# A change to a kernel

A Trainium2 kernel in raw Bass. Each change is traced through the code before it is run; then its result is given, and at the end why.

## The inputs

From the reference program:

~~~python
D_MODEL = 1024
BATCH = 1
SEQ = 2048
DEPTH = 1
DEC_BATCH = 8
DEC_SEQ = 8
PAST_LEN = 16384
PAGE_SIZE = 128
MIX_WIDTH = D_MODEL
CONV_DIM = MIX_WIDTH // 2
CONV_GROUPS = 8
CONV_W = 3
HGRN_DIM = MIX_WIDTH - CONV_DIM
HGRN_HEAD_DIM = 128
HGRN_HEADS = HGRN_DIM // HGRN_HEAD_DIM
HGRN_CHUNK = 64
IN_PROJ_DIM = 3 * CONV_DIM + 4 * HGRN_DIM
N_GROUPS = 4
EXPERTS_PER_GROUP = 8
N_EXPERTS = N_GROUPS * EXPERTS_PER_GROUP
TOP_K = 2
D_EXPERT = D_MODEL // 4
MOE_BLOCK = 128
LN_EPS = 1e-5
RMS_EPS = 1e-6
DEEPNORM_ALPHA = (2 * DEPTH) ** 0.25
DEEPNORM_BETA = (8 * DEPTH) ** -0.25
kernel_name = "hymba_conv_hgrn2_hmoe_deepnorm_step"
_drawn_inputs = setup_inputs
def setup_inputs(seed: int = 0) -> dict:
    key = jax.random.key(seed)
    ks = jax.random.split(key, 20)
    f32 = jnp.float32
    nrm = lambda k, shape, s: jax.random.normal(k, shape, f32) * s
    return {
        "x_prompt": nrm(ks[0], (BATCH, SEQ, D_MODEL), 1.0),
        "x_sample": nrm(ks[1], (DEC_BATCH, DEC_SEQ, D_MODEL), 1.0),
        "state_conv": nrm(ks[2], (DEPTH, DEC_BATCH, CONV_W - 1, CONV_DIM), 1.0),
        "state_hgrn": nrm(ks[3], (DEPTH, DEC_BATCH, HGRN_HEADS, HGRN_HEAD_DIM, HGRN_HEAD_DIM), 0.5),
        "c_prompt": nrm(ks[4], (BATCH, D_MODEL), 1.0),
        "c_sample": nrm(ks[5], (DEC_BATCH, D_MODEL), 1.0),
        "hgrn_lb_logits": nrm(ks[6], (DEPTH, HGRN_DIM), 0.5),
        "w_mod": nrm(ks[7], (DEPTH, D_MODEL, 6 * D_MODEL), 0.5 * D_MODEL ** -0.5),
        "b_mod": nrm(ks[8], (DEPTH, 6 * D_MODEL), 0.02),
        "w_in": nrm(ks[9], (DEPTH, D_MODEL, IN_PROJ_DIM), D_MODEL ** -0.5),
        "conv_w": nrm(ks[10], (DEPTH, CONV_W, CONV_DIM), CONV_W ** -0.5),
        "gnorm_w": 1.0 + nrm(ks[11], (DEPTH, HGRN_HEAD_DIM), 0.02),
        "w_out": nrm(ks[12], (DEPTH, MIX_WIDTH, D_MODEL), DEEPNORM_BETA * MIX_WIDTH ** -0.5),
        "ln_g": 1.0 + nrm(ks[13], (DEPTH, 2, D_MODEL), 0.02),
        "ln_b": nrm(ks[14], (DEPTH, 2, D_MODEL), 0.02),
        "w_router_group": nrm(ks[15], (DEPTH, D_MODEL, N_GROUPS), D_MODEL ** -0.5),
        "w_router_expert": nrm(ks[16], (DEPTH, D_MODEL, N_EXPERTS), D_MODEL ** -0.5),
        "w_e_gate": nrm(ks[17], (DEPTH, N_EXPERTS, D_MODEL, D_EXPERT), D_MODEL ** -0.5),
        "w_e_up": nrm(ks[18], (DEPTH, N_EXPERTS, D_MODEL, D_EXPERT), D_MODEL ** -0.5),
        "w_e_down": nrm(ks[19], (DEPTH, N_EXPERTS, D_EXPERT, D_MODEL), DEEPNORM_BETA * D_EXPERT ** -0.5),
    }
def setup_inputs(seed=0):
    import zlib
    import numpy as np
    out = dict(_drawn_inputs(seed))
    spreads = {}
    factors = {'state_hgrn': 6.848, 'gnorm_w': 112.337, 'state_conv': 4.267}
    for name, (base, spread) in spreads.items():
        noise = np.random.default_rng([zlib.crc32(name.encode()), seed]).standard_normal(out[name].shape)
        drawn = base * np.exp(spread * noise) if base else spread * noise
        out[name] = __import__('jax').numpy.asarray(drawn.astype(out[name].dtype))
    for name, factor in factors.items():
        out[name] = (out[name] * factor).astype(out[name].dtype)
    return out
~~~

## The kernel

This version passes the check below. Parts that the changes do not touch are left out, as marked.

~~~python
import math
from contextlib import ExitStack
import numpy as np
import concourse.bass as bass
from concourse import mybir
P = 128
D = 1024
KT = D // P
SEQ = 2048
DEC_B = 8
DEC_L = 8
NSAMP = DEC_B * DEC_L
# ... lines 13 to 27 left out
NE = 32
# ... lines 29 to 57 left out
def wait_apart(eng, sem, value, tick):
    eng.wait_ge(sem, value)
    eng.sem_inc(tick, 1)
# ... lines 61 to 72 left out
        sem = lambda name: ctx.enter_context(nc.semaphore(name))
# ... lines 74 to 283 left out
        sem = lambda name: ctx.enter_context(nc.semaphore(name))
# ... lines 285 to 1026 left out
def output_programs(nc, io, keep, scr, ctx, octx):
# ... lines 1028 to 1030 left out
    ident, neg_half, R = keep["ident"], keep["neg_half"], keep["R"]
    logits = R["logits"]
    BATCH = ((0, 4), (4, 8), (8, 12), (12, 16), (16, TILES))
    T = TILES
    LAST = T - 1
    sb = lambda name, shape, dt=F32: octx.enter_context(nc.sbuf_tensor(name, shape, dt))
    ps = lambda name, shape: octx.enter_context(nc.psum_tensor(name, shape, F32))
    sem = lambda name: ctx.enter_context(nc.semaphore(name))
# ... lines 1039 to 1060 left out
    rstd = sb("rstd", [P, 1])
# ... lines 1062 to 1075 left out
        sem(n) for n in ("prod2", "pm_read", "z_rdy", "var_rdy", "rs_rdy", "x1_rdy", "u2_rdy"))
# ... lines 1077 to 1081 left out
        sem(n) for n in ("gd_rdy", "gs_rdy", "dm_rdy", "w_rdy", "mm_rdy", "rk_rdy", "dest_rdy", "sc_out"))
# ... lines 1083 to 1087 left out
    def rows_of(t):
        return NSAMP if t == LAST else P
    def sync(sp):
# ... lines 1091 to 1130 left out
        for s in range(2):
            n_out = 16 * (LAST // 2 + (1 - s))
# ... lines 1133 to 1195 left out
    def gpsimd(pool):
# ... lines 1197 to 1199 left out
        pool.memset(logits[:, LAST, :], 0.0)
# ... lines 1201 to 1216 left out
        pool.memset(R["valid"][NSAMP:P, LAST:T], 0.0)
# ... lines 1218 to 1225 left out
        def root(t):
            n = rows_of(t)
            pool.wait_ge(var_rdy, t + 1)
            pool.tensor_tensor(rstd[0:n, :], ve[0:n, :], neg_half[0:n, 0:1], ALU.pow).then_inc(rs_rdy, 1)
# ... lines 1230 to 1242 left out
        for t in range(T):
            root(t)
            if t < LAST:
# ... lines 1246 to 1259 left out
    def tensor(pe):
# ... lines 1261 to 1307 left out
        for t in range(2, T):
# ... lines 1309 to 1315 left out
            if 3 < t < LAST:
# ... lines 1317 to 1320 left out
            for k in range(KT // 2, KT):
                if k == KT - 1 and 3 < t < LAST:
# ... lines 1323 to 1327 left out
            elif 3 < t < LAST:
                fold_halves(t - 3)
        for t in range(LAST - 3, T):
# ... lines 1331 to 1335 left out
    def vector(dve):
# ... lines 1337 to 1343 left out
        def residual(t):
# ... lines 1345 to 1347 left out
            if t == LAST:
# ... lines 1349 to 1360 left out
        def norm(t):
# ... lines 1362 to 1368 left out
            dve.scalar_tensor_tensor(x1[0:n, s, :], z[0:n, :], rstd[0:n, :], ln1[0:n, 1, :], ALU.mult, ALU.add).then_inc(x1_rdy, 1)
        def modulate_last():
            n, s, u = NSAMP, LAST % 2, u2s[LAST % UR]
            dve.wait_ge(u2_out[LAST % UR], 16 * (LAST // UR))
            dve.wait_ge(uT_ps, LAST - UR + 1)
# ... lines 1374 to 1421 left out
            dve.wait_ge(lg_sb, b)
            pick_groups(dve, R, a, b, gd_rdy)
            pick_first(dve, R, a, b)
            pick_second(dve, R, a, b, dm_rdy, mm_rdy)
            place_rows(dve, R, rk, a, b, gs_rdy, w_rdy, rk_rdy, i, dest_rdy)
    return {"sync": sync, "scalar": scalar, "gpsimd": gpsimd, "tensor": tensor, "vector": vector}
def gate_up_w(buf, s):
    return buf[:, bass.ds(s, 1), 0:KT * 2 * DE].rearrange("p a (k f) -> p (a k) f", k=KT // 2)
def load_gate_up(eng, io, keep, e, s):
    eng.dma_start(gate_up_w(keep["gu_raw"], s), io["w_e_gu"][bass.ds(e, 1)].rearrange("e k p f -> p (e k) f")).then_inc(keep["wgu_in"], 16)
def w_slot(buf, s, lo, hi):
    return buf[:, bass.ds(s, 1), lo:hi].rearrange("p a w -> p (a w)")
def split_high(act, keep, e, a, s, r):
    lo, hi = a * KT * DE, (a + 1) * KT * DE
    act.activation(w_slot(keep["gu_hi"], s, lo, hi), w_slot(keep["gu_raw"], r, lo, hi), ACT.Copy).then_inc(keep["gu_h"], 1)
def split_low(dve, keep, e, a, s, r):
    lo, hi = a * KT * DE, (a + 1) * KT * DE
    dve.wait_ge(keep["gu_h"], 2 * e + (a + 1))
    dve.tensor_tensor(w_slot(keep["gu_lo"], s, lo, hi), w_slot(keep["gu_raw"], r, lo, hi),
                      w_slot(keep["gu_hi"], s, lo, hi).bitcast(F32), ALU.subtract).then_inc(keep["gu_l"], 1)
X_GU, X_DN = 2 * KT * DE // D, DE // P
XKEPT = RAW * X_GU + (RAW - 1) * X_DN
def x1_slot(keep, t):
    i = t % XKEPT
    buf, per = (keep["gu_raw"], X_GU) if i < RAW * X_GU else (keep["dn_w"], X_DN)
    i -= 0 if i < RAW * X_GU else RAW * X_GU
    return buf[:, (NE - RAW + i // per) % RAW, (i % per) * D:(i % per + 1) * D]
def load_x1(eng, keep, scr, t, n):
    eng.dma_start(x1_slot(keep, t)[0:n, :], scr["x1"][t * P:t * P + n, :]).then_inc(keep["x1_in"][t % XKEPT], 16)
def load_down(eng, io, keep, e, s):
    eng.dma_start(keep["dn_w"][:, bass.ds(s, 1), :].rearrange("p a (k n) -> p (a k) n", k=DE // P),
                  io["w_e_down"][0, bass.ds(e, 1)].rearrange("e (k p) n -> p (e k) n", p=P)).then_inc(keep["wd_in"], 16)
def expert_phase(nc, io, keep, scr, outs, ectx, output):
    R = keep["R"]
    T = TILES
    ident, blk_tab, exp_tab = keep["ident"], keep["blk_tab"], keep["exp_tab"]
    gu_hi, gu_lo, dn_w, gu_l = keep["gu_hi"], keep["gu_lo"], keep["dn_w"], keep["gu_l"]
    wgu_in, wd_in = keep["wgu_in"], keep["wd_in"]
    KD = DE // P
    GU = 2 * DE
    WG = KT * GU
    AHEAD = 4
    RING = 8
    MAXB = 2 * TILES + NE
    with ExitStack() as ctx:
        sb = lambda name, shape, dt=F32: ectx.enter_context(nc.sbuf_tensor(name, shape, dt))
        ps = lambda name, shape: ectx.enter_context(nc.psum_tensor(name, shape, F32))
        sem = lambda name: ctx.enter_context(nc.semaphore(name))
        xg = sb("xg", [P, 2, D])
        x_hi = sb("x_hi", [P, 2, KT * P], F32R)
        x_lo = sb("x_lo", [P, 2, KT * P], F32R)
        gsig = sb("gsig", [P, DE])
        gsil = sb("gsil", [P, DE])
        hh = sb("hh", [P, DE])
        hhT = sb("hhT", [P, KD, P])
        y_sb = sb("y_sb", [P, 2, D])
        ids_ring = sb("ids_ring", [P, RING, 4], I32)
        ids_now = sb("ids_now", [P, 4], I32)
        ids_cur = sb("ids_cur", [P, 2, 4], I32)
        ecap, pidx, base = R["ecap"], R["pidx"], R["base"]
        cnt = sb("cnt", [P, NE])
        cnt_i = sb("cnt_i", [P, NE], I32)
        nb_i = sb("nb_i", [P, NE], I32)
        nb = sb("nb", [P, NE])
        cum = sb("cum", [P, 2, NE])
        cmp_, cmp2 = sb("cmp_", [P, NE]), sb("cmp2", [P, NE])
        eg, gst = sb("eg", [P, 1]), sb("gst", [P, 1])
        odd = sb("odd", [1, 1], I32)
        tab_f = sb("tab_f", [P, 2])
        rk = ps("rk_last", [P, 512])
        g2_in, ln_in = sem("g2_in"), sem("ln2_in")
        dest_rdy, sc_out = keep["dest_rdy"], keep["sc_out"]
        tab_rdy, tab_ps, tab_sb = sem("tab_rdy"), sem("tab_ps"), sem("tab_sb")
        ph = ps("ph", [P, 2, 512])
        px = ps("pxe", [P, 1024])
        pht = ps("pht", [P, 512])
        py = ps("py", [P, 1024])
        ids_in, xg_in, y_out = sem("ids_in"), sem("xg_in"), sem("y2_out")
        xT_ps, x_h, x_l = sem("xTe_ps"), sem("xe_h"), sem("xe_l")
        gu, sig, h_rdy = sem("gu_done"), sem("sig_done"), sem("h_rdy")
# ... lines 1502 to 1507 stand in the diff
        def blocks_before(eng, e):
            return eng.value_load(exp_tab[0:1, bass.ds(e, 1)], min_val=0, max_val=MAXB)
        def expert_loop(eng, split_gu, block_work):
            def expert(e, gu_next, final=False):
                first = blocks_before(eng, e)
                last = eng.snap(eng.value_load(exp_tab[0:1, bass.ds(e + 1, 1)], min_val=1, max_val=MAXB) - 1)
                with eng.If_lt(eng.to_reg(first), eng.to_reg(last)):
                    with eng.Fori(first, last) as g:
                        block_work(g, None)
                if gu_next is not None:
                    split_gu(gu_next, 0, last)
                block_work(last, gu_next, final)
            with eng.Fori(0, NE - 2) as e:
                expert(e, e + 2)
            expert(NE - 2, None)
            expert(NE - 1, None, True)
        ectx.close()
        combine = combine_programs(nc, keep, scr, outs, ctx)
        with nc.Block() as block:
            @block.sync
            def _(sp):
                def gate_up(e, s):
                    if not (isinstance(e, int) and e < RAW):
                        wait_apart(sp, gu_l, 2 * (e - RAW) + 2, tick)
                    wait_apart(sp, wgu_in, 16 * e, tick)
                    load_gate_up(sp, io, keep, e, s)
                def down(e, s):
                    if not (isinstance(e, int) and e < RAW):
                        wait_apart(sp, dn, blocks_before(sp, e - (RAW - 1)) + 1, tick)
                    wait_apart(sp, wd_in, 16 * e, tick)
                    load_down(sp, io, keep, e, s)
                output["sync"](sp)
                for e in range(RAW):
                    if e:
                        sp.wait_ge(xg_in, 16)
                        for landed in (wgu_in, wd_in):
                            sp.wait_ge(landed, 16 * e)
                    load_gate_up(sp, io, keep, e, e)
                    load_down(sp, io, keep, e, e)
                sp.dma_start(keep["ln2"][:, 0, :], row_bcast(io["ln_g"][0, 1], P)).then_inc(ln_in, 16)
                sp.dma_start(keep["ln2"][:, 1, :], row_bcast(io["ln_b"][0, 1], P)).then_inc(ln_in, 16)
                sp.dma_start(keep["gate_p"][:, :], row_bcast(scr["mod"][0, 3 * D:4 * D], P)).then_inc(g2_in, 16)
                for b in range(DEC_B):
                    sp.dma_start(keep["gate_s"][b * DEC_L:(b + 1) * DEC_L, :],
                                 row_bcast(scr["mod"][b + 1, 3 * D:4 * D], DEC_L)).then_inc(g2_in, 16)
                sp.wait_ge(g2_in, 16 * (1 + DEC_B))
                sp.wait_ge(ln_in, 32)
                sp.wait_ge(tab_sb, 1)
                sp.wait_ge(xg_in, 32)
                gate_up(3, 0)
                with sp.Fori(4, NE) as e:
                    gate_up(e, sp.snap(e % RAW))
                    down(e - 1, sp.snap((e - 1) % RAW))
                down(NE - 1, (NE - 1) % RAW)
                for t in range(RAW * X_GU):
                    sp.wait_ge(gu_l, 2 * (NE - RAW + t // X_GU) + 2)
                    load_x1(sp, keep, scr, t, P)
                for i in range(RAW - 1):
                    wait_apart(sp, dn, blocks_before(sp, NE - RAW + i + 1) + 1, tick)
                    for t in range(RAW * X_GU + i * X_DN, RAW * X_GU + (i + 1) * X_DN):
                        load_x1(sp, keep, scr, t, P)
                lead = blocks_before(sp, NE + 1)
                wait_apart(sp, y_out, 16 * lead + 32, tick)
                wait_apart(sp, ids_in, 16 * lead + 16 * (AHEAD + 1), tick)
                wait_apart(sp, xg_in, 16 * lead + 16 * AHEAD, tick)
                combine["sync"](sp)
            @block.gpsimd
            def _(pool):
                def place(buf, i):
                    return buf[:, bass.ds(i, 1), :].rearrange("p a c -> p (a c)")
                def fetch_ids(b, at_ring):
                    at = pool.value_load(blk_tab[0:1, bass.ds(P + b, 1)], min_val=0, max_val=(NE + 1) * (CAP // P) - 1)
                    pool.dma_start(place(ids_ring, at_ring), scr["list"][bass.ds(at * P, P), :]).then_inc(ids_in, 16)
                def gather(b, at_ring, half):
                    pool.tensor_copy(ids_now[:, :], place(ids_ring, at_ring)).then_inc(kept, 1)
                    wait_apart(pool, kept, b, tick)
                    pool.indirect_dma_start(xg[:, half, :], None, scr["u2"],
                                            bass.IndirectOffsetOnAxis(ap=ids_now[:, 0:1], axis=0)).then_inc(xg_in, 16)
                output["gpsimd"](pool)
                for n in range(2):
                    pool.wait_ge(keep["x1_out"][n], 16 * (T // 2 + (1 - n)))
                for n, stored in enumerate(keep["u2_out"]):
                    pool.wait_ge(stored, 16 * len(range(n, T, len(keep["u2_out"]))))
                pool.wait_ge(sc_out, 16 * 2 * T)
                pool.dma_start(ids_ring[:, 0, :], scr["list"][0:P, :]).then_inc(ids_in, 16)
# ... lines 1593 to 1598 stand in the diff
                for b in range(1, AHEAD):
                    pool.wait_ge(ids_in, 16 * b + 16)
                    fetch_ids(b + 1, b + 1)
                    pool.wait_ge(xg_in, 16 * b)
                    if b >= 2:
                        pool.wait_ge(xT_ps, b - 1)
                    gather(b, b, b % 2)
                def block(g, half):
                    prefetch(g, half)
                    store_rows(g, half)
                def prefetch(g, half):
                    ahead = g + AHEAD
                    wait_apart(pool, ids_in, 16 * ahead + 16, tick)
                    fetch_ids(ahead + 1, (ahead + 1) % RING)
# ... lines 1613 to 1623 stand in the diff
                block(1, 1)
                with pool.Fori(2, lead, 2) as g:
# ... lines 1626 to 1632 stand in the diff
                combine["gpsimd"](pool)
            @block.scalar
            def _(act):
                def split_gu(e, a, last=None):
                    if a == 0:
                        act.wait_ge(wgu_in, 16 * e + 16)
                    if last is not None:
                        act.wait_ge(gu, last + 1)
                    split_high(act, keep, e, a, act.snap(e % 2), act.snap(e % RAW))
                def x_evac(b, half):
                    act.wait_ge(xT_ps, b + 1)
                    act.activation(x_hi[:, bass.ds(half, 1), :].rearrange("p a w -> p (a w)"), px[:, :], ACT.Copy).then_inc(x_h, 1)
                def sigmoid(b, half):
                    act.wait_ge(gu, b + 1)
                    act.activation(gsig[:, :], bank(half, 0, DE), ACT.Sigmoid).then_inc(sig, 1)
                def block_work(g, gu_next, final=False):
                    now, nxt = act.snap(g % 2), act.snap((g + 1) % 2)
                    if not final:
                        act.wait_ge(hT, g + 1)
                        act.activation(hhT[:, :, :], pht[:, 0:KD * P].rearrange("p (k t) -> p k t", k=KD), ACT.Copy).then_inc(hT_sb, 1)
                        x_evac(g + 2, now)
                        sigmoid(g + 1, nxt)
                    if gu_next is not None:
                        split_gu(gu_next, 1)
                    act.wait_ge(dn, g + 2)
                    act.wait_ge(cur, g + 1)
                    act.activation(y_sb[:, bass.ds(now, 1), :].rearrange("p a d -> p (a d)"), py[:, :], ACT.Copy,
                                   scale=ids_cur[:, bass.ds(now, 1), 2:3].rearrange("p a c -> p (a c)").bitcast(F32)).then_inc(y_rdy, 1)
                output["scalar"](act)
                def split_first(e):
                    act.wait_ge(wgu_in, 16 * e + 16)
                    for a in range(2):
                        split_high(act, keep, e, a, e, e)
                split_first(0)
                act.sem_inc(y_rdy, 1)
                x_evac(0, 0)
                x_evac(1, 1)
                sigmoid(0, 0)
                split_first(1)
                act.wait_ge(tab_sb, 1)
                expert_loop(act, split_gu, block_work)
                combine["scalar"](act)
            @block.vector
            def _(dve):
                def split_gu(e, a, last=None):
                    split_low(dve, keep, e, a, dve.snap(e % 2), dve.snap(e % RAW))
                def x_evac(b, half):
                    dve.wait_ge(x_h, b + 1)
                    dve.tensor_tensor(x_lo[:, bass.ds(half, 1), :].rearrange("p a w -> p (a w)"), px[:, :],
                                      x_hi[:, bass.ds(half, 1), :].rearrange("p a w -> p (a w)").bitcast(F32), ALU.subtract).then_inc(x_l, 1)
                def gate(b, half):
                    dve.wait_ge(sig, b + 1)
                    dve.tensor_tensor(gsil[:, :], bank(half, 0, DE), gsig[:, :], ALU.mult)
                    dve.drain()
                    dve.tensor_tensor(hh[:, :], bank(half, DE, GU), gsil[:, :], ALU.mult).then_inc(h_rdy, 1)
                def block_work(g, gu_next, final=False):
                    if not final:
                        x_evac(g + 2, dve.snap(g % 2))
                        gate(g + 1, dve.snap((g + 1) % 2))
                    else:
                        dve.wait_ge(hT, g + 1)
                        dve.tensor_copy(hhT[:, :, :], pht[:, 0:KD * P].rearrange("p (k t) -> p k t", k=KD)).then_inc(hT_sb, 1)
                    if gu_next is not None:
                        split_gu(gu_next, 1)
                output["vector"](dve)
                dve.tensor_tensor(cnt[:, :], base[:, T, :], ecap[:, :], ALU.subtract)
                dve.drain()
                dve.tensor_scalar(cnt[:, :], cnt[:, :], float(P - 1), None, ALU.add)
                dve.drain()
                dve.tensor_copy(cnt_i[:, :], cnt[:, :])
                dve.drain()
                dve.tensor_scalar(nb_i[:, :], cnt_i[:, :], 7, None, ALU.logical_shift_right)
                dve.drain()
                dve.tensor_copy(nb[:, :], nb_i[:, :])
                dve.drain()
                dve.tensor_scalar(nb[:, :], nb[:, :], 1.0, None, ALU.max)
                dve.drain()
                dve.tensor_copy(cum[:, 0, :], nb[:, :])
                dve.drain()
                src = 0
                step = 1
                while step < NE:
                    dve.tensor_copy(cum[:, 1 - src, 0:step], cum[:, src, 0:step])
                    dve.tensor_tensor(cum[:, 1 - src, step:NE], cum[:, src, step:NE], cum[:, src, 0:NE - step], ALU.add)
                    dve.drain()
                    src, step = 1 - src, step * 2
                dve.tensor_scalar(cmp_[:, :], cum[:, src, :], pidx[:, :], None, ALU.is_le)
                dve.drain()
                dve.tensor_reduce(eg[:, :], cmp_[:, :], axis=AX.X, op=ALU.add)
                dve.tensor_tensor(cmp2[:, :], cmp_[:, :], nb[:, :], ALU.mult)
                dve.drain()
                dve.tensor_reduce(gst[:, :], cmp2[:, :], axis=AX.X, op=ALU.add)
                dve.tensor_scalar(tab_f[:, 0:1], eg[:, :], float(NE - 1), None, ALU.min)
                dve.drain()
                dve.tensor_tensor(gst[:, :], pidx[:, :], gst[:, :], ALU.subtract)
                dve.tensor_scalar(eg[:, :], eg[:, :], float(CAP // P), None, ALU.mult)
                dve.drain()
                dve.tensor_tensor(tab_f[:, 1:2], eg[:, :], gst[:, :], ALU.add)
                dve.drain().then_inc(tab_rdy, 1)
                dve.memset(exp_tab[:, 0:1], 0)
                dve.tensor_copy(exp_tab[:, 1:NE + 1], cum[0:1, src, :])
                dve.tensor_scalar(exp_tab[:, NE + 1:NE + 2], cum[0:1, src, NE - 1:NE], -2.0, None, ALU.add)
                dve.drain()
                dve.tensor_scalar(odd[:, :], exp_tab[:, NE:NE + 1], 1, None, ALU.bitwise_and)
                dve.drain()
                dve.tensor_tensor(exp_tab[:, NE:NE + 1], exp_tab[:, NE:NE + 1], odd[:, :], ALU.add)
                dve.tensor_tensor(exp_tab[:, NE + 1:NE + 2], exp_tab[:, NE + 1:NE + 2], odd[:, :], ALU.add)
# ... lines 1740 to 1745 stand in the diff
                x_evac(1, 1)
                gate(0, 0)
                for a in range(2):
                    split_low(dve, keep, 1, a, 1, 1)
                dve.wait_ge(tab_sb, 1)
                expert_loop(dve, split_gu, block_work)
                combine["vector"](dve)
            @block.tensor
            def _(pe):
                def expert_of(b):
                    return pe.value_load(blk_tab[0:1, bass.ds(b, 1)], min_val=0, max_val=NE - 1)
                def transposes(b, half):
                    pe.wait_ge(xg_in, 16 * b + 16)
                    if not (isinstance(b, int) and b == 0):
                        pe.wait_ge(x_l, b)
                    for k in range(KT):
                        last = pe.transpose(px[:, k * P:(k + 1) * P], xg[:, half, k * P:(k + 1) * P], ident[:, :])
                    last.then_inc(xT_ps, 1)
                def gate_up(b, e, s, half, mid):
                    pe.wait_ge(gu_l, 2 * e + 1)
                    pe.wait_ge(x_l, b + 1)
                    for k in range(KT):
                        if k == KT // 2:
                            mid()
                            pe.wait_ge(gu_l, 2 * e + 2)
                        for m, (x, w) in enumerate(((x_hi, gu_hi), (x_hi, gu_lo), (x_lo, gu_hi))):
                            last = pe.matmul(ph[:, half, :], x[:, half, k * P:(k + 1) * P], w_slot(w, s, k * GU, (k + 1) * GU),
                                             start=(k == 0 and m == 0), stop=(k == KT - 1 and m == 2))
                    last.then_inc(gu, 1)
                output["tensor"](pe)
                pe.wait_ge(dest_rdy, 5)
                pe.wait_ge(tab_rdy, 1)
                for c in range(2):
                    last = pe.matmul(rk[0:1, c * P:(c + 1) * P], tab_f[:, c:c + 1], ident[:, :], start=True, stop=True)
                last.then_inc(tab_ps, 1)
                pe.sem_inc(dn, 1)
                transposes(0, 0)
                gate_up(0, 0, 0, 0, lambda: transposes(1, 1))
                pe.wait_ge(tab_sb, 1)
                lead = blocks_before(pe, NE + 1)
                def hidden_transposes(g):
                    pe.wait_ge(h_rdy, g + 1)
                    for k in range(KD):
                        last = pe.transpose(pht[:, k * P:(k + 1) * P], hh[:, k * P:(k + 1) * P], ident[:, :])
                    last.then_inc(hT, 1)
                def down(g, s_down, e_now):
                    pe.wait_ge(hT_sb, g + 1)
                    pe.wait_ge(wd_in, 16 * e_now + 16)
                    pe.wait_ge(y_rdy, g + 1)
                    for k in range(KD):
                        for hf in range(2):
                            at = k * D + hf * 512
                            last = pe.matmul(py[:, hf * 512:(hf + 1) * 512], hhT[:, k, :], w_slot(dn_w, s_down, at, at + 512),
                                             start=(k == 0), stop=(k == KD - 1))
                    last.then_inc(dn, 1)
                def block_step(g, half):
                    e_now, e_next = expert_of(g), expert_of(g + 1)
                    s_down, s_next = pe.snap(e_now % RAW), pe.snap(e_next % 2)
                    def between():
                        hidden_transposes(g)
                        transposes(g + 2, half)
                    gate_up(g + 1, e_next, s_next, 1 - half, between)
                    down(g, s_down, e_now)
                def last_step(g):
                    e_now = expert_of(g)
                    s_down = pe.snap(e_now % RAW)
                    hidden_transposes(g)
                    down(g, s_down, e_now)
                with pe.Fori(0, lead, 2) as g:
                    block_step(g, 0)
                    block_step(pe.snap(g + 1), 1)
                block_step(lead, 0)
                last_step(pe.snap(lead + 1))
                combine["tensor"](pe)
def combine_programs(nc, keep, scr, outs, ctx):
    T = TILES
    LAST = T - 1
    R = 8
    sb = lambda name, shape, dt=F32: ctx.enter_context(nc.sbuf_tensor(name, shape, dt))
    ps = lambda name, shape: ctx.enter_context(nc.psum_tensor(name, shape, F32))
    sem = lambda name: ctx.enter_context(nc.semaphore(name))
    gate_p, gate_s, ln2, x1_in = keep["gate_p"], keep["gate_s"], keep["ln2"], keep["x1_in"]
# ... lines 1828 to 1830 left out
    zg = sb("zg4", [P, 2, D])
# ... lines 1832 to 1834 left out
    rstd = sb("rstd4", [P, 3])
    off = sb("off4", [P, 3])
    nmean = sb("nmean4", [P, 3])
# ... lines 1838 to 1842 left out
    ysum, weighed, z_rdy, mean_rdy, var_rdy, off_rdy, zn_rdy, zg_rdy, o_rdy, fin_rdy = (
        sem(n + "4") for n in ("ysum", "weighed", "z_rdy", "mean_rdy", "var_rdy", "off_rdy", "zn_rdy", "zg_rdy", "o_rdy", "fin_rdy"))
    op, os_ = outs[0][0], outs[1].rearrange("b l d -> (b l) d")
    def rows_of(t):
        return NSAMP if t == LAST else P
    def sync(sp):
# ... lines 1849 to 1853 left out
        def store(t):
            n = rows_of(t)
            if t == LAST:
                sp.wait_ge(fin_rdy, 1)
            else:
                sp.wait_ge(o_rdy, t + 1)
# ... lines 1860 to 1863 left out
            if t + R < T:
                load_y(t + R)
            if t + XKEPT < T:
                sp.wait_ge(z_rdy, t + 1)
                load_x1(sp, keep, scr, t + XKEPT, rows_of(t + XKEPT))
            store(t)
        for s in range(4):
            sp.wait_ge(o_out[s], 16 * len(range(s, T, 4)))
    def scalar(act):
        def spread(t):
            n, h = rows_of(t), t % 3
            act.wait_ge(z_rdy, t + 1)
            act.activation(sq[0:n, :], z[0:n, h, :], ACT.Square, bias=total[0:n, h:h + 1], scale=-float(D), accum_out=square[0:n, h:h + 1])
            act.drain().then_inc(var_rdy, 1)
        def centre(t):
            n, h = rows_of(t), t % 3
            act.wait_ge(off_rdy, t + 1)
            if t:
                act.wait_ge(zg_rdy, t)
            act.activation(ps_n[0:n, :], z[0:n, h, :], ACT.Identity, bias=off[0:n, h:h + 1], scale=rstd[0:n, h:h + 1]).then_inc(zn_rdy, 1)
        for t in range(T):
            spread(t)
            if t:
                centre(t - 1)
    def gpsimd(pool):
        def root(t):
            n, h = rows_of(t), t % 3
            pool.wait_ge(z_rdy, t + 1)
            pool.tensor_scalar(nmean[0:n, h:h + 1], total[0:n, h:h + 1], -1.0 / D, None, ALU.mult).then_inc(mean_rdy, 1)
            pool.wait_ge(var_rdy, t + 1)
            pool.tensor_scalar(ve[0:n, h:h + 1], square[0:n, h:h + 1], float(D) ** -3, LN_EPS, ALU.mult, ALU.add)
            pool.drain()
            pool.tensor_tensor(rstd[0:n, h:h + 1], ve[0:n, h:h + 1], keep["neg_half"][0:n, 0:1], ALU.pow)
            pool.drain()
            if t == LAST:
                pool.sem_inc(off_rdy, 1)
            else:
                pool.tensor_tensor(off[0:n, h:h + 1], nmean[0:n, h:h + 1], rstd[0:n, h:h + 1], ALU.mult).then_inc(off_rdy, 1)
        def shift(t):
            n = rows_of(t)
            pool.wait_ge(zg_rdy, t + 1)
            if t >= 4:
                pool.wait_ge(o_out[t % 4], 16 * (t // 4))
            pool.tensor_tensor(o[0:n, t % 4, :], zg[0:n, t % 2, :], ln2[0:n, 1, :], ALU.add).then_inc(o_rdy, 1)
        for t in range(T):
            root(t)
            if t >= 2:
                shift(t - 2)
        shift(LAST - 1)
    def tensor(pe):
        for t in range(T):
            n, s = rows_of(t), t % R
            pe.wait_ge(in_[s], 16 * (t // R) + 16)
            if t >= 2:
                pe.wait_ge(weighed, t - 1)
            for k in range(2):
                for hf in range(2):
                    last = pe.matmul(ps_y[t % 2][0:n, hf * 512:(hf + 1) * 512], keep["ident"][0:n, 0:n],
                                     y2[0:n, s, k, hf * 512:(hf + 1) * 512], start=(k == 0), stop=(k == 1))
            last.then_inc(ysum, 1)
    def vector(dve):
        def weigh(t):
            n = rows_of(t)
            dve.wait_ge(ysum, t + 1)
            dve.tensor_tensor(ps_w[0:n, :], ps_y[t % 2][0:n, :], (gate_s if n < P else gate_p)[0:n, :], ALU.mult).then_inc(weighed, 1)
        def measure(t):
            n, h = rows_of(t), t % 3
            if t >= 3:
                dve.wait_ge(zn_rdy, t - 2)
            dve.wait_ge(x1_in[t % XKEPT], 16 * (t // XKEPT) + 16)
            dve.scalar_tensor_tensor(z[0:n, h, :], x1_slot(keep, t)[0:n, :], ALPHA, ps_w[0:n, :], ALU.mult, ALU.add,
                                     accum_out=total[0:n, h:h + 1])
            dve.drain().then_inc(z_rdy, 1)
        def scale(t):
            n = rows_of(t)
            dve.wait_ge(zn_rdy, t + 1)
            if t >= 2:
                dve.wait_ge(o_rdy, t - 1)
            dve.tensor_tensor(zg[0:n, t % 2, :], ps_n[0:n, :], ln2[0:n, 0, :], ALU.mult).then_inc(zg_rdy, 1)
        def finish(t):
# ... lines 1944 to 1953 stand in the diff
            measure(t)
# ... lines 1955 to 1961 stand in the diff
    T, BT = TILES, 4
    R = {n: sb(n, [P, BT]) for n in ("gmax", "gsum", "psel", "gidx", "m1", "m2", "e1", "dm", "w1", "w2")}
    R.update({n: sb(n, [P, BT, NG]) for n in ("gd", "gs1", "gs2", "gr", "ge", "gq")})
    R.update({n: sb(n, [P, BT, NE]) for n in ("lem", "lem2", "eq1", "oh1", "oh2", "posf", "tmp", "mm")})
    R.update({
        "logits": sb("logits", [P, T, NG + NE]),
        "valid": sb("valid", [P, T]),
        "base": sb("base", [P, T + 1, NE]),
        "dest_f": sb("dest_f", [P, T, 2]),
        "dest": sb("dest", [P, T, 2], I32),
        "rows": sb("rows", [P, T, 2, 4], I32),
        "cj_g": sb("cj_g", [P, NG]),
        "cj_e": sb("cj_e", [P, NE]),
        "ecap": sb("ecap", [P, NE]),
        "pidx": sb("pidx", [P, 1]),
    })
    return R
def over_tiles(ap, a, b, n):
    return ap[:, 0:b - a].rearrange("p (t a) -> p t a", a=1).broadcast_to([P, b - a, n])
def same_tiles(ap, a, b, n):
    return ap[:, :].rearrange("p (a j) -> p a j", a=1).broadcast_to([P, b - a, n])
def pick_groups(dve, R, a, b, gd_rdy):
    t = slice(0, b - a)
    lg, le = R["logits"][:, a:b, 0:NG], R["logits"][:, a:b, NG:NG + NE]
    gd, gq, ge, tmp, lem = R["gd"][:, t, :], R["gq"][:, t, :], R["ge"][:, t, :], R["tmp"][:, t, :], R["lem"][:, t, :]
    dve.tensor_reduce(R["gmax"][:, t], lg, axis=AX.X, op=ALU.max)
    dve.drain()
    dve.tensor_tensor(gd, lg, over_tiles(R["gmax"], a, b, NG), ALU.subtract)
    dve.drain().then_inc(gd_rdy, 1)
    dve.tensor_scalar(gq, gd, 0.0, None, ALU.is_equal)
    dve.drain()
    dve.tensor_tensor(ge, gq, same_tiles(R["cj_g"], a, b, NG), ALU.mult)
    dve.tensor_copy(tmp, le)
    dve.drain()
    dve.tensor_reduce(R["gidx"][:, t], ge, axis=AX.X, op=ALU.min)
    dve.drain()
    dve.tensor_tensor(gq, same_tiles(R["cj_g"], a, b, NG), over_tiles(R["gidx"], a, b, NG), ALU.is_equal)
    dve.drain()
    dve.tensor_scalar(gq, gq, -1.0, BIG, ALU.add, ALU.mult)
    dve.drain()
    pen = gq.rearrange("p t (g a) -> p (t g) a", a=1).broadcast_to([P, (b - a) * NG, EPG])
    dve.tensor_tensor(lem.rearrange("p t (g e) -> p (t g) e", e=EPG), tmp.rearrange("p t (g e) -> p (t g) e", e=EPG), pen, ALU.add)
    dve.drain()
def pick_top(dve, R, a, b, src, val, onehot):
    t = slice(0, b - a)
    eq1, tmp = R["eq1"][:, t, :], R["tmp"][:, t, :]
    dve.tensor_reduce(R[val][:, t], R[src][:, t, :], axis=AX.X, op=ALU.max)
    dve.drain()
    dve.tensor_tensor(eq1, R[src][:, t, :], over_tiles(R[val], a, b, NE), ALU.is_equal)
    dve.drain()
    dve.tensor_tensor(tmp, eq1, same_tiles(R["cj_e"], a, b, NE), ALU.mult)
    dve.drain()
    dve.tensor_reduce(R["e1"][:, t], tmp, axis=AX.X, op=ALU.min)
    dve.drain()
    dve.tensor_tensor(R[onehot][:, t, :], same_tiles(R["cj_e"], a, b, NE), over_tiles(R["e1"], a, b, NE), ALU.is_equal)
    dve.drain()
def pick_first(dve, R, a, b):
    t = slice(0, b - a)
    pick_top(dve, R, a, b, "lem", "m1", "oh1")
    dve.scalar_tensor_tensor(R["lem2"][:, t, :], R["oh1"][:, t, :], -BIG, R["lem"][:, t, :], ALU.mult, ALU.add)
    dve.drain()
def pick_second(dve, R, a, b, dm_rdy, mm_rdy):
    t = slice(0, b - a)
    pick_top(dve, R, a, b, "lem2", "m2", "oh2")
    dve.tensor_tensor(R["dm"][:, t], R["m1"][:, t], R["m2"][:, t], ALU.subtract)
    dve.tensor_tensor(R["tmp"][:, t, :], R["oh1"][:, t, :], R["oh2"][:, t, :], ALU.add)
    dve.drain().then_inc(dm_rdy, 1)
    dve.tensor_tensor(R["mm"][:, t, :], R["tmp"][:, t, :],
                      R["valid"][:, a:b].rearrange("p (t a) -> p t a", a=1).broadcast_to([P, b - a, NE]), ALU.mult)
    dve.drain().then_inc(mm_rdy, 1)
def count_rows(pe, keep, rk, a, b, rk_rdy):
    n = (b - a) * NE
    mf = keep["R"]["mm"][:, 0:b - a, :].rearrange("p t e -> p (t e)")
    pe.matmul(rk[:, 0:n], keep["tri"][:, :], mf, start=True, stop=True)
    pe.matmul(rk[:, 256:256 + n], keep["ones"][:, :], mf, start=True, stop=True).then_inc(rk_rdy, 1)
def group_shares(act, R, a, b, gs_rdy):
    t = slice(0, b - a)
    act.activation(R["gs1"][:, t, :], R["gd"][:, t, :], ACT.Sigmoid)
    act.activation(R["gs2"][:, t, :], R["gd"][:, t, :], ACT.Sigmoid, scale=-1.0).then_inc(gs_rdy, 1)
def pair_shares(act, R, a, b, w_rdy):
# ... lines 2042 to 2078 left out
def build(nc, io, outs):
# ... lines 2080 to 2087 left out
    with ExitStack() as ctx:
# ... lines 2089 to 2129 left out
            "R": routing_tiles(sb),
# ... lines 2131 to 2134 left out
        keep.update({"gate_p": sb("gate_p", [P, D]), "gate_s": sb("gate_s", [NSAMP, D]), "ln2": sb("ln2", [P, 2, D]),
                     "gu_raw": sb("w_gu_raw", [P, RAW, 2 * KT * DE]), "dn_w": sb("w_dn_w", [P, RAW, DE // P * D])})
        keep["x1_in"] = [ctx.enter_context(nc.semaphore("x1_in%d" % i)) for i in range(XKEPT)]
# ... lines 2138 to 2172 left out
~~~

## The check

Each version is built for the chip and then run in the instruction-level simulator with its race detector on. The run must end, and the outputs must be finite and agree with the reference within bounds. A version can fail by a data race, a semaphore race, a deadlock, NaN or inf, wrong values, a read of memory that it has not written, or a refusal by the build. The simulator fills memory that was never written with NaN and refuses most reads of bytes that still belong to an earlier tile.

## Change 1, to the kernel above

~~~diff
--- before.py
+++ after.py
@@ -1502,6 +1502,7 @@
         hT, hT_sb = sem("hT_ps"), sem("hT_sb")
         dn, y_rdy, cur = sem("dn_done"), sem("y_rdy"), sem("cur_rdy")
         kept = sem("kept")
+        first_gather = sem("first_gather")
         tick = keep["tick"]
         def bank(half, lo, hi):
             return ph[:, bass.ds(half, 1), lo:hi].rearrange("p a f -> p (a f)")
@@ -1593,6 +1594,7 @@
                 pool.wait_ge(ids_in, 16)
                 pool.indirect_dma_start(xg[:, 0, :], None, scr["u2"],
                                         bass.IndirectOffsetOnAxis(ap=ids_ring[:, 0, 0:1], axis=0)).then_inc(xg_in, 16)
+                pool.sem_inc(first_gather, 1)
                 pool.wait_ge(tab_sb, 1)
                 lead = blocks_before(pool, NE + 1)
                 fetch_ids(1, 1)
@@ -1613,11 +1615,11 @@
                     wait_apart(pool, xg_in, 16 * ahead, tick)
                     wait_apart(pool, xT_ps, ahead - 1, tick)
                     gather(ahead, ahead % RING, half)
-                def store_rows(g, half):
+                def store_rows(g, half, last=False):
                     pool.tensor_copy(ids_cur[:, half, :], place(ids_ring, g % RING)).then_inc(cur, 1)
                     wait_apart(pool, cur, g + 1, tick)
                     wait_apart(pool, y_rdy, g + 2, tick)
-                    if not (isinstance(g, int) and g == 0):
+                    if not last and not (isinstance(g, int) and g == 0):
                         wait_apart(pool, y_out, 16 * g, tick)
                     pool.indirect_dma_start(scr["y2"], bass.IndirectOffsetOnAxis(ap=ids_cur[:, half, 1:2], axis=0), y_sb[:, half, :], None).then_inc(y_out, 16)
                 block(0, 0)
@@ -1626,7 +1628,7 @@
                     block(g, 0)
                     block(pool.snap(g + 1), 1)
                 store_rows(lead, 0)
-                store_rows(pool.snap(lead + 1), 1)
+                store_rows(pool.snap(lead + 1), 1, True)
                 wait_apart(pool, y_out, 16 * lead + 32, tick)
                 wait_apart(pool, ids_in, 16 * lead + 16 * (AHEAD + 1), tick)
                 wait_apart(pool, xg_in, 16 * lead + 16 * AHEAD, tick)
@@ -1740,6 +1742,7 @@
                 dve.wait_ge(tab_ps, 1)
                 dve.tensor_copy(blk_tab[:, :], rk[0:1, 0:2 * P])
                 dve.drain().then_inc(tab_sb, 1)
+                dve.wait_ge(first_gather, 1)
                 for a in range(2):
                     split_low(dve, keep, 0, a, 0, 0)
                 x_evac(0, 0)
@@ -1944,10 +1947,10 @@
             n, h = rows_of(t), t % 3
             dve.wait_ge(o_out[t % 4], 16 * (t // 4))
             dve.wait_ge(mean_rdy, t + 1)
-            dve.scalar_tensor_tensor(zg[0:n, t % 2, :], z[0:n, h, :], nmean[0:n, h:h + 1], ln2[0:n, 0, :], ALU.add, ALU.mult)
+            dve.scalar_tensor_tensor(o[0:n, t % 4, :], z[0:n, h, :], nmean[0:n, h:h + 1], ln2[0:n, 0, :], ALU.add, ALU.mult)
             dve.wait_ge(off_rdy, t + 1)
             dve.drain()
-            dve.scalar_tensor_tensor(o[0:n, t % 4, :], zg[0:n, t % 2, :], rstd[0:n, h:h + 1], ln2[0:n, 1, :], ALU.mult, ALU.add).then_inc(fin_rdy, 1)
+            dve.scalar_tensor_tensor(o[0:n, t % 4, :], o[0:n, t % 4, :], rstd[0:n, h:h + 1], ln2[0:n, 1, :], ALU.mult, ALU.add).then_inc(fin_rdy, 1)
         for t in range(T):
             weigh(t)
             dve.drain()
@@ -1955,7 +1958,6 @@
             if t >= 2:
                 scale(t - 2)
         scale(LAST - 1)
-        dve.wait_ge(o_rdy, LAST - 1)
         finish(LAST)
     return {"sync": sync, "scalar": scalar, "gpsimd": gpsimd, "tensor": tensor, "vector": vector}
 def routing_tiles(sb):
~~~

### Trace

1. The hunks, in order.
- H1: declares semaphore `first_gather`.
- H2: GpSimd adds `pool.sem_inc(first_gather, 1)` after the first indirect gather into `xg[:, 0, :]`.
- H3: `store_rows` gains `last`; when it is set, the wait `y_out >= 16 * g` is skipped.
- H4: `store_rows(lead + 1, 1, True)` sets it for the final store into `scr["y2"]` from `y_sb[:, 1, :]`.
- H5: VectorE adds `dve.wait_ge(first_gather, 1)` between `tab_sb` and `split_low` of expert 0.
- H6: `finish` writes its intermediate to `o[0:n, t % 4, :]` instead of `zg[0:n, t % 2, :]`, then updates `o` in place.
- H7: `dve.wait_ge(o_rdy, LAST - 1)` before `finish(LAST)` is removed.

2. H1. One more semaphore against the 256 on the core, of which some are reserved. The total cannot be formed from the printed lines, and growth is one.

3. H2 and H5: can the new wait close a cycle? Before `sem_inc(first_gather, 1)` the pool runs `output["gpsimd"]`, then waits on `x1_out`, `u2_out`, `sc_out >= 16 * 2 * T` and `ids_in >= 16`. VectorE reaches the new wait after `output["vector"]`, the table build and `tab_sb`.
- The pool's `wait_ge(tab_sb, 1)` comes after the increment, so it plays no part.
- The later printed VectorE signals are `gu_l`, `x_l` and `h_rdy`. None of the pool's printed waits before the increment names them.
- `tab_ps` needs `dest_rdy >= 5` and `tab_rdy`, both raised earlier on VectorE.
- The bodies of `output["gpsimd"]` and `output["sync"]` are partly left out.
No cycle shows in the printed lines.

4. `first_gather` itself: one increment, one wait for 1. Only that increment can meet the wait. It fires at issue of the gather, not at landing, but VectorE never reads `xg`; `x_evac(0, 0)` still waits `x_h >= 1`. The wait only delays `split_low`, and the neighbouring `xg_in` increment is untouched.

5. H3 and H4, the counts of `y_out`. Each store adds 16. Stores run g = 0, 1, then the loop 2 … lead−1, then lead and lead+1, so there are lead+2 in all and the final value is `16 * lead + 32`.
- g = 0: no wait.
- g = 1: waits 16. g = 2: waits 32. g = lead: waits `16 * lead`.
- g = lead+1: before, waited `16 * lead + 16`; now no wait.
So stores lead and lead+1 are in flight together on `y_out`.

6. Can a wait on `y_out` be met by mixed increments? The Trainium skill, DMA: Bandwidth & Descriptors, warns that with two DMAs in flight on one semaphore an intermediate value can be filled by the later DMA's engines.
- The pool's wait `16 * lead` has passed before store lead is issued, so it sees only stores 0 … lead−1.
- The one intermediate value, `16 * lead + 16`, was waited only by the removed line.
- The remaining waits are `wait_apart(pool, y_out, 16 * lead + 32, tick)` and the same on `sp`. That value needs all 32 increments of both stores.
Among the printed waits none is ambiguous.

7. Do the two stores clash in memory? Sources: `y_sb[:, 0, :]` and `y_sb[:, 1, :]`. Offsets: `ids_cur[:, 0, 1:2]` and `ids_cur[:, 1, 1:2]`.
- `ids_cur[:, 1, :]` is rewritten at `store_rows(lead+1)`. Its last DMA reader is store lead−1, complete at `y_out >= 16 * lead`, waited in `store_rows(lead)`. ScalarE's read of it for g = lead−1 ended at `y_rdy >= lead + 1`, also waited.
- ScalarE rewrites `y_sb[:, 1, :]` after `cur >= lead + 2`, which is raised after that same `16 * lead` wait.
- Destinations are rows of `scr["y2"]` named by column 1 of each block's list. Two blocks naming one row would now be unordered. The code that fills `scr["list"]`, padding entries included, is left out (lines 2042 to 2078 among others), so this is not decided by the printed lines. It stays the open point of this hunk.

8. The removed `wait_apart` also drops one `sem_inc(tick, 1)`. No printed line waits on `tick`. The next pool instruction after `wait_apart(pool, y_rdy, …)` is the indirect DMA, as already happens at g = 0.

9. H7: what did `o_rdy >= LAST - 1` guard? SEQ 2048 / 128 gives 16 tiles plus the sample tile, so T = 17 and LAST = 16, which agrees with `BATCH` ending `(16, TILES)`. `shift(t)` raises `o_rdy` to t+1. The value 15 means `shift(14)` is done, and `shift(14)` reads `zg[:, 14 % 2 = 0, :]`. The old `finish(16)` wrote `zg[:, 16 % 2 = 0, :]`. The new `finish` touches no `zg`, so the hazard leaves with the write.

10. Did that wait also order the write to `o`? `finish(16)` writes `o[0:64, 0, :]`. Slot 0 holds tiles 0, 4, 8 and 12.
- Last writer: `shift(12)`. Last reader: `store(12)`, issued after `sp.wait_ge(o_rdy, 13)`.
- `finish` opens with `dve.wait_ge(o_out[t % 4], 16 * (t // 4))`, that is `o_out[0] >= 64`, four stores: tiles 0, 4, 8, 12.
- The store DMA line is left out (1860 to 1863). The closing `16 * len(range(s, T, 4))` gives 80 for s = 0, five stores, which fits one increment of 16 per tile on `o_out[t % 4]`.
- The fifth store waits `fin_rdy >= 1`, so 64 can be met only by those four.
Both writes to `o` come after this wait. The pool's remaining shifts 13, 14 and 15 write slots 1, 2 and 3.

11. Other `o_rdy` waits. `scale(15)` waits `o_rdy >= 14`, the end of `shift(13)` reading `zg[:, 1, :]`, and is unchanged. `sp` still waits t+1 for t up to 15. No progress depended on the removed line.

12. H6, inputs and legality. `z[0:64, 16 % 3 = 1, :]` was written by `measure(16)`, followed by `dve.drain()`. `nmean` is covered by `mean_rdy >= 17` and `rstd` by `off_rdy >= 17`, raised after `pool.drain()`. These reads are as before.
- The new read of `o[0:64, 0, :]` follows the first `scalar_tensor_tensor` on the same engine. The Trainium skill, VectorE: DVE Perf Modes, says the per-op flush does not make such a read safe; here an explicit `dve.drain()` stands between the two.
- All 64 rows read were just written under the name `o`.
- The second op has output and first input on exactly the same elements, with no shifted overlap. It has two tensor inputs, so no two-port mode applies.
- All operands start at partition 0. `o` is read by a DMA and written by the pool, so it is in SBUF. Its declaration, and so its dtype, is left out.
The value is `(z + nmean) * g * rstd + b`, the same arithmetic as before.

13. Weighing. No fault follows from the printed lines. The riskiest new access in printed code is the earlier write to `o[0:64, 0, :]`, closed by `dve.wait_ge(o_out[t % 4], 16 * (t // 4))`. The two stores in flight are closed for the semaphore by the waits at `16 * lead + 32`. What remains possible is a shared destination row in `scr["y2"]` between blocks lead and lead+1, which would show as a data race but rests on unprinted lines. The version is expected to pass.

Verdict before the run: it passes the check (chance of passing: 66 in 100).

### Result

The version failed with a data race.

~~~text
RaceCondition: Single-core race (core 0)
WRITE(y2_scratch) without proper synchronization with prior op WRITE(y2_scratch) that updates y2_out to 784, but this WRITE only waited on y2_out >= 768 since its last clear or decrement (16 increments before that are not counted). Both are SDMA packets (numbered per (queue, engine) ring, over the whole run, in the order their producers registered them): prior is packet #189 on SWDGE queue 0 (qPoolDynamic) engine 8; current is packet #190 on SWDGE queue 0 (qPoolDynamic) engine 8: same ring (engine 8), but no packet from #189 up to (not including) #190 carries DMB or WB, and a bit on the later  [cut]
Prior Instruction I-10875 :  PL DMACopy out=[dt.float32@y2_scratch_set:[[1024, 4352], [1, 1024]]] in=[dt.float32@y_sb_set:[[2048, 128], [1, 1024]], dt.int32@ids_cur_set+1:[[8, 128], [1, 1]], R[Pool_last_index_10873]] queue=qPoolDynamic mode=Copy oob_is_err=True cce_op=AluOpType.bypass single_packet=False ant_dge_precooked=False  update:S[y2_out]+=16
Current Instruction I-10893 :  PL DMACopy out=[dt.float32@y2_scratch_set:[[1024, 4352], [1, 1024]]] in=[dt.float32@y_sb_set+1024:[[2048, 128], [1, 1024]], dt.int32@ids_cur_set+5:[[8, 128], [1, 1]], R[Pool_last_index_10891]] queue=qPoolDynamic mode=Copy oob_is_err=True cce_op=AluOpType.bypass single_packet=False ant_dge_precooked=False  update:S[y2_out]+=16
~~~

## Trying a fix

Step 7 left this fault open. The prior write, from `y_sb[:, 0, :]`, is store `lead` and brings `y2_out` to 784, so `lead` is 48; store 49 waited only for 768. Same-ring writes are unordered. The call's `True` must go, restoring 784; the message is cut.

~~~diff
--- before.py
+++ after.py
@@ -1629,5 +1629,5 @@
                     block(pool.snap(g + 1), 1)
                 store_rows(lead, 0)
-                store_rows(pool.snap(lead + 1), 1, True)
+                store_rows(pool.snap(lead + 1), 1)
                 wait_apart(pool, y_out, 16 * lead + 32, tick)
                 wait_apart(pool, ids_in, 16 * lead + 16 * (AHEAD + 1), tick)
~~~

With `last` false, store 49 waits for `16 * 49 = 784`, all increments through store 48, before it writes `scr["y2"]`. The g = 0 exemption has no earlier store to race with. No semaphore, tile or increment of `y_out` is added. The first run stopped before `combine`, so the in-place `finish` and its dropped `o_rdy` wait are still untested; `o_out[0] >= 64` orders that slot, so the remaining risk is small. Chance of passing: 92 in 100.

The patched version passed the check.

The pass confirms that restoring the wait for 784 ends the reported race; the patched version was not run on a chip. The patch cures the fault by ordering the two stores, and gives up their overlap, the aim of H3 and H4. The `last` parameter of `store_rows` stays, but no call sets it now. H1, H2 and H5 to H7 passed together in this version; none was tested alone.

## Why change 1 failed

The deciding rule comes from the Trainium skill, DMA: Bandwidth & Descriptors: DMAs on one queue and engine are not ordered in their writes, and the ordering that a kernel author has is a wait on the first one's completion semaphore. In the passing kernel every store after g = 0 waits for its predecessor. Harm on a chip is unsettled: it depends on whether a shared row is read.

The trace in hindsight. Step 7 reached the place and left it: "Two blocks naming one row would now be unordered … so this is not decided by the printed lines." Step 13 then counted the open point as a pass: "No fault follows from the printed lines." It also ranked the write to `o[0:64, 0, :]` as the riskiest new access in printed code, although the two unordered scatters into `scr["y2"]` are printed as well.

The printed code gave reason for doubt. Block counts are rounded up (`float(P - 1)`, shift by 7, `ALU.max` with 1.0, `odd`), while every store sends all partitions of `y_sb[:, half, :]`, so padding entries need destination rows too. Steps 6 and 7 had also shown that the removed wait was not needed for the semaphore count, `y_sb` or `ids_cur`. Ordering the writes to `scr["y2"]` was the job left for it. Step 3's list of the later VectorE signals leaves out `hT_sb` and the semaphores of `combine`; none of the pool's printed waits before the increment names these either. The counts of step 5 hold on recount.

To carry over. When a change drops the wait on a DMA's completion before a later DMA that may read or write the bytes the first one writes, check that something else, such as another wait on that completion, still orders them or that the bytes are disjoint. For two indirect scatters into one tensor this means disjoint index lists, padding entries included. Issuing both from the same queue does not order them.
